# A change to a kernel

A Trainium2 kernel in Tile. Each change is traced through the code before it is run; then its result is given, and at the end why.

## The inputs

From the reference program:

~~~python
D_MODEL = 1024
BATCH = 1
SEQ = 512
DEPTH = 1
D_MIX = D_MODEL
HEAD_DIM = 64
D_RWKV = D_MIX // 2
D_NSA = D_MIX - D_RWKV
RWKV_HEADS = D_RWKV // HEAD_DIM
NSA_Q_HEADS = D_NSA // HEAD_DIM
NSA_KV_HEADS = 2
NSA_GROUP = NSA_Q_HEADS // NSA_KV_HEADS
D_KV = NSA_KV_HEADS * HEAD_DIM
LORA_W = 64
LORA_A = 64
LORA_G = 128
RWKV_SIZES = (D_RWKV, D_RWKV, D_RWKV, LORA_W, LORA_A, LORA_G)
N_RWKV_COLS = sum(RWKV_SIZES)
CMP_BLOCK = 32
CMP_STRIDE = 16
CMP_HIDDEN = 256
SEL_BLOCK = 64
SEL_TOPK = 16
WINDOW = 512
Q_BLOCK = 128
NSA_SIZES = (D_NSA, D_KV, D_KV, D_KV, D_KV, D_KV, D_KV, 3 * NSA_Q_HEADS)
N_NSA_COLS = sum(NSA_SIZES)
N_IN = N_RWKV_COLS + N_NSA_COLS
D_FF = -(-8 * D_MODEL // (3 * 256)) * 256
NORM_EPS = 1e-6
GN_EPS = 64e-5
NEG = -1e30
BIG = 1e30
DEPTH_2 = 2
MEM_LEN = 256
CONV_CH = D_MODEL // 4
CONV_WIDTH = 31
CONV_PAD = (CONV_WIDTH - 1) // 2
DIFF_HEADS = 4
DIFF_W = D_MODEL // 2
DIFF_DV = DIFF_W // DIFF_HEADS
DIFF_DH = DIFF_DV // 2
MEM_HEADS = 4
def setup_inputs(seed=0):
    out = dict(first_inputs(seed))
    for name, value in second_inputs(seed + 1).items():
        if name != "x":
            out[name + "_2"] = value
    return out
def setup_inputs(seed=0):
    import zlib
    import numpy as np
    out = dict(_drawn_inputs(seed))
    spreads = {}
    factors = {'norm1_g': 2.976,
     'rwkv_k_k': 44.72,
     'rwkv_k_a': 5.858,
     'rwkv_lnx_w': 53.248,
     'rwkv_lnx_b': 22.342,
     'nsa_pe_k': 26.89,
     'norm2_g': 10.521,
     'conv_b_2': 8.0,
     'conv_ln_g_2': 34.886,
     'conv_ln_b_2': 30.26,
     'lambda_q2_2': 4.333,
     'diff_norm_g_2': 22.869,
     'nsa_pe_v': 4.393,
     'mem_2': 4.582,
     'w_mem_kv_2': 4.281,
     'b_out_2': 4.93}
    for name, (base, spread) in spreads.items():
        noise = np.random.default_rng([zlib.crc32(name.encode()), seed]).standard_normal(out[name].shape)
        drawn = base * np.exp(spread * noise) if base else spread * noise
        out[name] = __import__('jax').numpy.asarray(drawn.astype(out[name].dtype))
    for name, factor in factors.items():
        out[name] = (out[name] * factor).astype(out[name].dtype)
    return out
~~~

## The kernel

This version passes the check below. Parts that the changes do not touch are left out, as marked.

~~~python
import math
from contextlib import ExitStack
import concourse.bass as bass
import concourse.tile as tile
from concourse import mybir
from concourse._compat import with_exitstack
F32 = mybir.dt.float32
F32R = mybir.dt.float32r
AF = mybir.ActivationFunctionType
OP = mybir.AluOpType
AX = mybir.AxisListType
PSUM = bass.MemoryType.PSUM
DRAM = bass.MemoryType.DRAM
T = 512
D = 1024
NT = T // 128
# ... lines 17 to 20 left out
             (32, 28), (46, 29), (64, 30), (91, 31), (512, None)]
def consts():
    import numpy as np
    p, t = np.arange(128)[:, None], np.arange(128)[None]
    q, x, c = p % 64, np.arange(64)[None], np.arange(512)[None]
    end = 16 * np.arange(31)[None, None] + 31 - 128 * np.arange(NT)[None, :, None] - p[:, :, None]
    hot = np.zeros((32, 1024))
    for (o0, b), (o1, _) in zip(T5_STARTS[:-1], T5_STARTS[1:]):
        hot[b, o0 + 511:o1 + 511] = 8.0
    a = [np.eye(128),
         np.full((128, 32), -0.5),
         np.where((t >= p) & (t // 64 == p // 64), -math.exp(-0.5), 0.0),
# ... lines 33 to 39 stand in the diff
    return {"k_a": cat(a), "k_b": cat(b), "k_hot": hot.astype(np.float32)}
@with_exitstack
def tile_hybrid_blocks(ctx: ExitStack, tc: tile.TileContext, I, out):
    nc = tc.nc
    dve, act, pool = nc.vector, nc.scalar, nc.gpsimd
    P = {"pin": False, "pinsp": True, "lo": dve, "cut": 1}
    class engine:
        def __init__(self, eng, key):
            self.eng, self.key = eng, key
        def __getattr__(self, op):
            def call(*a, **k):
                i = getattr(self.eng, op)(*a, **k)
                if P[self.key]:
                    tc.keep_in_program_order(i)
                return i
            return call
    pe, sp = engine(nc.tensor, "pin"), engine(nc.sync, "pinsp")
    def scope(st, name, bufs=1, **kw):
        return st.enter_context(tc.tile_pool(name=name, bufs=bufs, reuse_waits="tile", **kw))
    const = ctx.enter_context(tc.tile_pool(name="const", bufs=1))
    small = ctx.enter_context(tc.tile_pool(name="small", bufs=8))
# ... lines 61 to 69 stand in the diff
    def open_weights(st, raw, bufs, **kw):
        P["w"] = scope(st, "w", bufs, **kw)
        P["raw"] = raw
    def open_acc(st):
        P["acc"] = scope(st, "acc", 2, space=PSUM)
        P["tags"] = ["acx", "acc"]
    def acc_tile():
        P["tags"].append(P["tags"].pop(0))
        return P["acc"].tile([128, 512], F32, name="acc", tag=P["tags"][0])
    def sm(n, name, bufs=8):
        return small.tile([128, n], F32, name=name, tag=f"s{n}", bufs=bufs)
    def x_tile(name, dtype=F32):
        return xp.tile([128, 4, T], dtype, name=name, tag="x")
# ... lines 83 to 86 left out
    def toks(tt):
        return slice(tt * 128, (tt + 1) * 128)
    def xsel(X):
        return lambda k, tt: xk(X, k, toks(tt))
    def cols_of(name, vecs, dst):
        n = sum(v.shape[0] // 128 for v in vecs)
        rows = small.tile([128, 128], F32, name=name + "_rows", tag="rows", bufs=1)
        col, r = [], 0
        for v in vecs:
            k = v.shape[0] // 128
            sp.dma_start(rows[r:r + k, :], v.rearrange("(k p) -> k p", p=128))
            col.append(slice(r, r + k))
            r += k
        ps = bank("ps_cols", "pt")
        pe.transpose(ps[:, :n], rows[:n, :], ident[:n, :n])
        cols = dst.tile([128, n], F32, name=name)
        dve.tensor_copy(cols, ps[:, :n])
        return [cols[:, c] for c in col]
    def bcast_row(t, v, q=pool, pin=False):
        n = v.shape[0]
        i = q.dma_start(t, bass.AP(tensor=v.tensor, offset=v.offset, ap=[[0, 128], [1, n]]))
        if pin:
            tc.keep_in_program_order(i)
    def split_w(srcs, a, b, by_col=True, raw=None):
        if raw is None:
            raw = P["w"].tile([128, a, b], F32, name="wraw", tag="wraw", bufs=P["raw"])
        for dst, src in srcs:
            sp.dma_start(raw if dst is None else raw[:, :, dst] if by_col else raw[dst], src)
        wh = P["w"].tile([128, a, b], F32R, name="wh", tag="wh")
        wl = P["w"].tile([128, a, b], F32R, name="wl", tag="wl")
        act.copy(wh, raw)
        n = P["cut"] if P["lo"] is pool else 1
        for i in range(n):
            c = slice(i * a // n, (i + 1) * a // n)
            P["lo"].tensor_sub(wl[:, c], raw[:, c], wh[:, c].bitcast(F32))
# ... lines 122 to 126 left out
    def w_cols(w, cols):
        srcs, o = [], 0
        for c0, n in cols:
            srcs.append((slice(o, o + n), w[:, c0:c0 + n].rearrange("(k p) n -> p k n", p=128)))
            o += n
        return split_w(srcs, 8, 128)
    def fm_part(ps, wt, X, t0, t1):
        wh, wl = wt
        for k in range(8):
            mm3(ps[:, t0:t1], wh[:, k, :], wl[:, k, :], *xk(X, k, slice(t0, t1)), k == 0, k == 7)
    def fm_steps(ps, wt, X):
        wh, wl = wt
        for k in range(8):
            mm3(ps, wh[:, k, :], wl[:, k, :], *xk(X, k, slice(0, T)), k == 0, k == 7)
            if k % 2:
                yield
    def gemm_fm(w, cols, X, ntok=T):
        wt = w_cols(w, cols)
# ... lines 145 to 147 left out
    def gemm_fm_lead(jobs, X, mid=None, lo=(pool,)):
        ts, keep = [], P["lo"]
        for i, (w, cols) in enumerate(jobs):
            P["lo"] = lo[i % len(lo)]
            ts.append((acc_tile(), w_cols(w, cols)))
        P["lo"] = keep
# ... lines 154 to 158 left out
        return [ps for ps, _ in ts]
    def gemm_tm(w, k0, kt, n0, xs, evac, tail=2, rows=None, order=None, mid=None):
        ps = [acc_tile() for _ in range(NT)]
        chunks = []
        for c in order or range(0, kt, 2):
            n = min(2, kt - c)
            if rows:
                src = rows(w, k0 + c, n, slice(n0, n0 + 512))
            else:
                r0 = (k0 + c) * 128
                src = [(None, w[r0:r0 + n * 128, n0:n0 + 512].rearrange("(k p) n -> p k n", p=128))]
            chunks.append((c, n, src))
# ... lines 171 to 181 left out
        P["pin"] = mid is not None
        for tt in range(NT):
# ... lines 184 to 188 left out
    def rsqrt(o, v, n):
        pool.tensor_tensor(o, v, mhalf[:, :n], op=OP.pow)
    def half_stats(st, t, nh):
        dve.bn_stats(st[:, 6 * nh:6 * nh + 6], t[:, nh * 512:nh * 512 + 512])
    def rms_rstd(st, eps):
        mv, v, r = sm(2, "mv"), sm(1, "v"), sm(1, "r")
        dve.bn_aggr(mv, st)
        dve.scalar_tensor_tensor(v, mv[:, 0:1], mv[:, 0:1], mv[:, 1:2], op0=OP.mult, op1=OP.add)
        dve.tensor_scalar(v, v, eps, None, op0=OP.add)
        rsqrt(r, v, 1)
        return r
    def ln_inplace(t, stats, g_bc, b_bc, eps, cut=1, done=None):
        mv, v, r = sm(2, "mv"), sm(1, "v"), sm(1, "r")
        dve.bn_aggr(mv, stats)
        dve.tensor_scalar(v, mv[:, 1:2], eps, None, op0=OP.add)
        rsqrt(r, v, 1)
        for i in range(cut):
            c = slice(i * D // cut, (i + 1) * D // cut)
            dve.scalar_tensor_tensor(t[:, c], t[:, c], mv[:, 0:1], g_bc[:, c], op0=OP.subtract, op1=OP.mult)
            dve.scalar_tensor_tensor(t[:, c], t[:, c], r, b_bc[:, c], op0=OP.mult, op1=OP.add)
# ... lines 209 to 211 left out
    def to_feat(src, tt, X, a):
        TF.append(TF.pop(0))
        ps = bank("ps_t", TF[0], [128, 4, 128])
        for i in range(4):
            pe.transpose(ps[:, i, :], src[:, i * 128:(i + 1) * 128], ident)
        dh, dl = X[0][a][:, :, toks(tt)], X[1][a][:, :, toks(tt)]
        act.copy(dh, ps)
        dve.tensor_sub(dl, ps, dh.bitcast(F32))
    def stack_q(ps, e, q, bias=None):
        b, o = slice(64 * e, 64 * e + 64), slice(64 - 64 * e, 128 - 64 * e)
        if bias is None:
            act.copy(q[b], ps[b])
            dve.tensor_sub(q[o], ps[b], q[b].bitcast(F32))
        else:
            act.activation(q[b], ps[b], AF.Identity, bias=bias[b])
            dve.scalar_tensor_tensor(q[o], ps[b], bias[b], q[b].bitcast(F32), op0=OP.add, op1=OP.subtract)
    def stack_k(ps, e, kh, kl, bias=None):
        b = slice(64 * e, 64 * e + 64)
        for o in (slice(0, 64), slice(64, 128)):
            if bias is None:
                act.copy(kh[o], ps[b])
            else:
                act.activation(kh[o], ps[b], AF.Identity, bias=bias[b])
        for o in (slice(0, 64), slice(64, 128)):
            if bias is None:
                dve.tensor_sub(kl[o], ps[b], kh[b].bitcast(F32))
            else:
                dve.scalar_tensor_tensor(kl[o], ps[b], bias[b], kh[b].bitcast(F32), op0=OP.add, op1=OP.subtract)
# ... lines 240 to 249 left out
    tp = scope(stA, "mix1a", side="right")
    def tA(name, shape=None):
        return tp.tile(shape or [128, 512], F32, name=name, tag="t", bufs=8)
    def big(name, shape):
        return tp.tile(shape, F32, name=name, tag="big", bufs=5)
    misc = x_tile("misc")
    def on_all(name, v):
        t, row, one = big(name, [128, D]), misc[0:1, 0:2, :], misc[0:1, 2, 0:128]
        pool.memset(one, 1.0)
        sp.dma_start(row, v.rearrange("(o a n) -> o a n", o=1, a=2))
# ... lines 260 to 266 left out
    for tt in range(NT):
        t = big("xt", [128, D])
        sp.dma_start(t, x_in[toks(tt), :])
        xt.append(t)
        if tt == 0:
            sp.dma_start(ka, I["k_a"])
    X1 = new_x()
    junk = tA("junk", [128, 512])
    for tt in range(NT):
# ... lines 276 to 288 left out
        act.activation(dst, ps, AF.Copy, scale=omu[:, j:j + 1])
# ... lines 290 to 304 left out
        for tt in range(NT):
# ... lines 306 to 310 left out
        act.activation(k2, kf, AF.Square, scale=kkc[:, f:f + 1])
        act.activation(kr, kf, AF.Copy, scale=kkc[:, f:f + 1])
        sw, pw = tA("sw", [128, NT, 128]), bank("ps_w", "sc", [128, NT, 128])
        for tt in range(NT):
            pe.matmul(pw[:, tt, :], dwda[0:64, toks(tt)], w2s[0:64, f * 128:(f + 1) * 128], start=True, stop=True)
        dve.tensor_add(sw, pw, w0b[:, f * 128:(f + 1) * 128].unsqueeze(1).to_broadcast([128, NT, 128]))
        act.activation(sw, sw, AF.Tanh, scale=0.5)
# ... lines 318 to 327 left out
        act.activation(af, pa, AF.Tanh, bias=ha0[:, f:f + 1], scale=0.5)
# ... lines 329 to 333 left out
        for tt in range(NT):
# ... lines 335 to 337 left out
        act.activation(Ei, pl, AF.Exp, scale=-1.0)
        yield
        pi = bank("ps_i", "pt")
        for tt in range(NT):
# ... lines 342 to 375 left out
        for _ in range(3):
# ... lines 377 to 404 left out
        act.activation(sdg, sdg, AF.Tanh, scale=0.5)
        dve.tensor_scalar(sdg, sdg, 0.5, 0.5, op0=OP.mult, op1=OP.add)
    def compress(l8):
# ... lines 408 to 410 left out
        for nm in ("k", "v"):
            w1t.append(P["w"].tile([128, 4, 256], F32, name="w1t", tag="wraw", bufs=P["raw"]))
# ... lines 413 to 419 left out
    def vtk_steps():
        cols = [(slice(0, 128), nq + 896, 128), (slice(128, 280), nq + 1152, 152)]
# ... lines 422 to 430 left out
        for tt in range(NT):
# ... lines 432 to 472 left out
        for _ in range(n):
            if next(g, g) is g:
                return
    lead = gemm_fm_lead([(w_in, [(j * 128, 128)]) for j in (12, 4, 5, 6)], X1)
# ... lines 477 to 508 left out
        for _ in range((0, 0, 1, 3, 5, 9, 11, 12, 12).count(i)):
# ... lines 510 to 568 left out
    def q_load(n):
        raw, j, k4 = misc[:, n % 3, :].rearrange("p (k n) -> p k n", k=4), 1 + n // 2, n % 2 * 4
# ... lines 571 to 604 left out
    tp = scope(stC, "mix1c")
    RB = {"rg": 1, "rc": 1, "ry": 1, "ptb": 1}
    def tC(name, shape, bufs, tag=None, dtype=F32):
        return tp.tile(shape, dtype, name=name, tag=tag or name, bufs=bufs)
# ... lines 609 to 619 left out
    def nsa_compressed(j):
        bias, bc_ = tC("bias", [128, 2, T], 2), tC("bcmp", [128, NT, 2, 31], 1)
# ... lines 622 to 635 left out
        dve.tensor_reduce(m8, w, AX.X, OP.max, negate=True)
        on31 = lambda t: t.unsqueeze(3).to_broadcast([128, NT, 2, 31])
        dve.tensor_add(w, w, on31(m8))
        act.activation(w, w, AF.Exp, scale=0.125)
# ... lines 640 to 652 left out
    class nsa_unit:
        def __init__(u, j, qt, br, po):
            u.j, u.qt, u.br, u.po = j, qt, br, po
        def score(u):
            j, qt, br, n = u.j, u.qt, u.br, 128 * (u.qt + 1)
            bias = nsa[j][0]
# ... lines 659 to 762 left out
        py = rbank("ps_y", "ry", [128, 4, 64])
# ... lines 764 to 804 left out
    for c in range(8):
        tt, more = c // 2, c < 7
        seq.append((rwkv_rhs, c))
        if more:
            seq.append((rwkv_gram, c + 1, 0))
        seq.append((rwkv_solve, c))
# ... lines 811 to 813 left out
        if c % 2:
            if more:
                seq.append((rwkv_values, tt + 1))
            seq += [(rwkv_y, tt, 0), *last, (rwkv_y, tt, 1)]
        elif tt:
# ... lines 819 to 822 left out
    def q_steps(j):
        ps, ws = rbank("ps_q", "ry", [128, 512]), {}
        def split(k):
            wq = ws[k] = ws[k + 1] = tC("wq", [128, 2, 2, 128], 2, "yr", F32R)
            raw = raws[2 * j - 2 + k // 4][:, k % 4:k % 4 + 2]
            act.copy(wq[:, 0], raw)
            dve.tensor_sub(wq[:, 1], raw, wq[:, 0].bitcast(F32))
        split(0)
        for k in range(8):
# ... lines 832 to 834 left out
            mm3(ps, w[:, 0, k % 2, :], w[:, 1, k % 2, :], *xk(X1, k, slice(0, T)), k == 0, k == 7)
            if k % 4 == 3 and len(raws) < 6:
                raws.append(q_load(len(raws)))
# ... lines 838 to 844 left out
    def wout_rows(w, k, n, c):
        if k < 4:
            return [(slice(0, 128), w[k * 128:(k + n) * 128, c].rearrange("(k p) n -> p k n", p=128))]
        r = 512 + (k - 4) * 64
        return [(slice(64 * g, 64 * g + 64), w[r + 256 * g:r + 256 * g + 64 * n, c].rearrange("(k p) n -> p k n", p=64))
                for g in range(2)]
    def wout_split(c):
        raw = misc[:, 0:2, :]
        wts[c] = split_w(wout_rows(w_out, c, 2, slice(0, 512)), 2, 512, False, raw)
    def wo_part(c, tt):
# ... lines 855 to 858 left out
        for i in range(2):
            mm3(accs[tt], *xk(Y1, c + i, toks(tt)), wts[c][0][:, i, :], wts[c][1][:, i, :], c + i == 0, c + i == 7)
    def wo_steps():
        for tt in range(3):
# ... lines 863 to 865 left out
        for tt in range(3):
# ... lines 867 to 872 left out
    for j in range(4):
        po = []
        units += [nsa_unit(j, qt, br, po) for qt in QO for br in (1, 2)]
        comp.append(nsa_compressed(j))
    P["pin"] = True
    at, done = 0, 0
    def between(n=1):
# ... lines 880 to 882 left out
        if at == len(q_at) - 2:
            Y1[:] = new_x("y")
            g2s.append(tC("g2s", [128, 512], 1))
            sp.dma_start(g2s[0], I["rwkv_g2"][0])
# ... lines 887 to 892 left out
        if at in late:
# ... lines 894 to 899 left out
        if at in w_at:
            next(wgen)
    for _ in range(4):
        between()
    next(comp[0])
    for _ in range(4):
        between()
    next(comp[0])
    for i in range(34):
# ... lines 909 to 920 left out
        if i == 8:
            for h in range(4):
                sp.dma_start(skew[h], row[h:h + 1].to_broadcast([128, 1024]))
# ... lines 924 to 927 left out
    for tt in range(NT):
        pool.dma_start(y[tt], x_in[toks(tt), :])
    for _ in wgen:
# ... lines 931 to 934 left out
    cp = scope(ctx, "rows")
    def c4(name, shape=None, dtype=F32):
        return cp.tile(shape or [128, D], dtype, name=name, tag="c4", bufs=6)
    X2 = new_x()
    g2b = c4("g2b")
    bcast_row(g2b, I["norm2_g"][0])
    sts = [None] * NT
    def res_w1(nh):
        def f(tt, ps):
            h = y[tt]
            if nh == 0:
                sts[tt] = sm(12, "st")
            c = slice(nh * 512, nh * 512 + 512)
            dve.tensor_add(h[:, c], ps, h[:, c])
            half_stats(sts[tt], h, nh)
            if nh:
                r = rms_rstd(sts[tt], 1e-6)
                xn = c4("xn")
# ... lines 953 to 956 left out
    for tt in range(NT):
        wo_part(6, tt)
        res_w1(0)(tt, accs[tt])
    P["pin"] = False
# ... lines 961 to 965 left out
    def ffn(fp, up, w_down, parts, res, lead, pre=None, mid=None):
        j0 = 0
        for i, hk in enumerate(parts):
# ... lines 969 to 972 left out
            for j in range(j0, j0 + hk):
                hh, hl = (fp.tile([128, T], F32R, name=n, tag="hid", bufs=20) for n in ("hh", "hl"))
                h = up(j, lead.get(j))
                act.copy(hh, h)
                dve.tensor_sub(hl, h, hh.bitcast(F32))
                hid.append((hh, hl))
            def hsel(k, tt):
                return hid[k][0][:, toks(tt)], hid[k][1][:, toks(tt)]
# ... lines 981 to 986 left out
    lead = gemm_fm_lead([(w, [(j * 128, 128)]) for j in range(2) for w in (wg, wu)], X2, lo=(dve,))
    lead = {0: lead[0:2], 1: lead[2:4]}
    bc1 = [c4("bc") for _ in range(3)]
# ... lines 990 to 992 left out
    lay = []
    for l in range(2):
        lam0 = 0.8 - 0.6 * math.exp(-0.3 * l)
        cols = cols_of(
            f"c2{l}", [I[n + "_2"][l] for n in ("b_in", "conv_b", "conv_ln_g", "conv_ln_b")]
            + [I["conv_w_2"][l].rearrange("k c -> (k c)")], cp)
        half = [cp.tile([128, n], F32, name=f"half{n}{l}{i}") for i, n in enumerate((18, 2, 2))]
        for o, s in zip(half, (cols[0], cols[2], cols[3])):
            pool.tensor_scalar(o, s, 0.5, None, op0=OP.mult)
        lamt = c4("lamt", [128, 4, 64])
        for i, n in enumerate(("lambda_q1", "lambda_k1", "lambda_q2", "lambda_k2")):
            bcast_row(lamt[:, i, :], I[n + "_2"][l])
        ls = sm(2, "ls")
        for i in range(2):
            dve.tensor_tensor_reduce(lamt[:, 2 * i, :], lamt[:, 2 * i, :], lamt[:, 2 * i + 1, :], 1.0, 0.0,
                                     OP.mult, OP.add, ls[:, i:i + 1])
        act.activation(ls, ls, AF.Exp)
        nlam = cp.tile([128, 1], F32, name=f"nlam{l}")
        dve.scalar_tensor_tensor(nlam, ls[:, 1:2], -lam0, ls[:, 0:1], op0=OP.add, op1=OP.subtract)
# ... lines 1012 to 1018 stand in the diff
        act.activation(sg, pg, AF.Silu)
        dve.tensor_mul(sg, sg, pu)
        return sg
    def feats(tt, X):
        for a in range(2):
            to_feat(y[tt][:, 512 * a:512 * a + 512], tt, X, a)
    P["cut"] = 2
    def mid(tt, j):
        if (tt, j) in ((2, 3), (3, 2)):
            feats(tt - 2, nxt)
    def late_feats(X):
        return lambda i: feats(i + 1, X) if i in (1, 2) else None
    M = []
    def mem_feats():
        M[:] = [x_tile("mh", F32R), x_tile("ml", F32R)]
        M[:] = [m.rearrange("p a (b t) -> p (a b) t", b=2) for m in M]
        for mt in range(2):
            mr = c4("mr")
            pool.dma_start(mr, I["mem_2"][0][toks(mt), :])
            for a in range(2):
                TF.append(TF.pop(0))
                ps = bank("ps_t", TF[0], [128, 4, 128])
                for i in range(4):
                    pe.transpose(ps[:, i, :], mr[:, (4 * a + i) * 128:(4 * a + i + 1) * 128], ident)
                dh, dl = (m[:, 4 * a:4 * a + 4, toks(mt)] for m in M)
                act.copy(dh, ps)
                dve.tensor_sub(dl, ps, dh.bitcast(F32))
    def res1(i, last, nh):
        if last and nh:
            nxt[:] = new_x()
        def f(tt, ps):
            h = y[tt]
            c = slice(nh * 512, nh * 512 + 512)
            dve.tensor_add(h[:, c], ps, h[:, c])
            if last:
                if nh == 0:
                    sts[tt] = sm(12, "st"), sm(2, "sq")
# ... lines 1056 to 1059 left out
                if nh:
                    mv, v, r, s = sm(2, "mv"), sm(1, "v"), sm(1, "r"), sm(1, "s")
                    dve.tensor_add(v, sq[:, 0:1], sq[:, 1:2])
                    dve.tensor_scalar(v, v, 1.0 / D, 1e-6, op0=OP.mult, op1=OP.add)
                    dve.bn_aggr(mv, st)
                    dve.scalar_tensor_tensor(s, v, 1e-5, mv[:, 1:2], op0=OP.mult, op1=OP.add)
                    rsqrt(r, s, 1)
                    dve.scalar_tensor_tensor(h, h, mv[:, 0:1], bc1[1], op0=OP.subtract, op1=OP.mult)
                    dve.scalar_tensor_tensor(h, h, r, bc1[2], op0=OP.mult, op1=OP.add)
        return f
    with ExitStack() as st:
        fp = scope(st, "ffn1")
        ffn(fp, up1, I["ffn_w_down"][0], (8, 7, 7), res1, lead, mem_feats, mid)
    def res_ln(bc, scaled, last, nh, dst, pin=False):
        def f(tt, ps):
            h = y[tt]
            c = slice(nh * 512, nh * 512 + 512)
            if scaled:
                dve.scalar_tensor_tensor(h[:, c], h[:, c], ALPHA, ps, op0=OP.mult, op1=OP.add)
            else:
                i = dve.tensor_add(h[:, c], ps, h[:, c])
                if pin:
                    tc.keep_in_program_order(i)
            if last:
                if nh == 0:
                    sts[tt] = sm(12, "st")
                half_stats(sts[tt], h, nh)
                if nh:
                    ln_inplace(h, sts[tt], bc[0], bc[1], 1e-5, 2 if dst else 1, dst and (lambda c: dst(tt, c)))
        return f
    for l in range(2):
        X = list(nxt)
        stm = ExitStack()
# ... lines 1093 to 1133 stand in the diff
            wt = w_cols(wm, [(j * 128, 128)])
            ps = acc_tile()
            for k in range(8):
# ... lines 1137 to 1143 stand in the diff
            wh, wl = split_w([(None, wm[k4 * 128:(k4 + 4) * 128, 256:512]
                               .rearrange("(k p) n -> p k n", p=128))], 4, 256)
            for i in range(4):
                for mt in range(2):
                    mm3(pss[mt][:, 0:256], M[0][:, k4 + i, toks(mt)], M[1][:, k4 + i, toks(mt)], wh[:, i, :],
# ... lines 1149 to 1155 stand in the diff
        def v_steps():
            ps = [acc_tile() for _ in range(NT)]
            for c in range(0, 8, 2):
                wh, wl = split_w([(None, w_in2[c * 128:c * 128 + 256, 1536:2048]
                                   .rearrange("(k p) n -> p k n", p=128))], 2, 512)
                for tt in range(NT):
                    for k in range(2):
                        xh, xl = xk(X, c + k, toks(tt))
                        mm3(ps[tt], xh, xl, wh[:, k, :], wl[:, k, :], c + k == 0, c + k == 7)
                    if c == 6:
                        dve.tensor_add(vt2[:, tt, :], ps[tt], vb)
                    yield
        def head_proj(h, out):
# ... lines 1169 to 1171 left out
            for e in range(2):
                stack_k(ps, e, kt[:, 2 * e, :], kt[:, 2 * e + 1, :], bic[:, 8 + h:9 + h])
            ps, wt = acc_tile(), w_cols(w_in2, [((4 + h) * 128, 128)])
            yield from fm_steps(ps, wt, X)
            q = [lt("q", None, F32R, "q") for _ in range(2)]
            for e in range(2):
                stack_q(ps, e, q[e], bic[:, 4 + h:5 + h])
            W = c4("W", [128, 896])
# ... lines 1180 to 1182 left out
        def yk(k, s):
            return tuple(p[:, s] for p in ym[k])
        def feat_of(f, src, tag=None, dst=None):
            ps = tag("ps_t") if tag else bank("ps_t", "pt")
            for tt in range(NT):
                pe.transpose(ps[:, toks(tt)], src(tt), ident)
            if dst:
                ym[f] = [lt("ym", None, F32R, t) for t in dst]
            dh, dl = yk(f, slice(0, T))
            act.copy(dh, ps)
            dve.tensor_sub(dl, ps, dh.bitcast(F32))
        class unit:
            def __init__(u, h, qt, hd):
                u.h, u.qt, u.hd = h, qt, hd
            def score(u):
                q, kt, W = hp[u.h]
                qt, sums, es = u.qt, sm(2, "sums"), []
                for e in range(2):
                    ps = bank("ps_s", "sc")
                    scores(ps, q[e][:, toks(qt)], kt[:, 2 * e, :], kt[:, 2 * e + 1, :])
                    e_ = lt("e", tag="e")
                    nm = sm(1, "nm")
                    dve.tensor_tensor_reduce(e_, ps, W[:, 384 - 128 * qt:896 - 128 * qt], -0.125, 3e38,
                                             OP.add, OP.min, nm)
                    act.activation(e_, e_, AF.Exp, bias=nm, scale=-1.0, accum_out=sums[:, e:e + 1])
                    es.append(e_)
                rc, ra = sm(2, "rc"), sm(1, "ra")
                dve.reciprocal(rc, sums)
                dve.scalar_tensor_tensor(ra, rc[:, 1:2], nlam, sums[:, 0:1], op0=OP.mult, op1=OP.mult)
                dve.scalar_tensor_tensor(es[0], es[1], ra, es[0], op0=OP.mult, op1=OP.add)
                if qt == 0:
                    u.hd[:] = [None, sm(4, "f4"), sm(4, "ss4")]
# ... lines 1215 to 1217 left out
            def turn(u, e):
# ... lines 1219 to 1221 left out
                for k in range(NT):
                    pe.transpose(pt[:, k, :], u.e[:, toks(k)], ident)
                u.aT = lt("aT", [128, 4, 128], tag="aT")
                act.copy(u.aT, pt)
            def value(u):
# ... lines 1227 to 1230 left out
                for k in range(NT):
                    pe.matmul(u.po[:, qt, :], u.aT[:, k, :], vt2[:, k, h * 128:(h + 1) * 128],
                              start=k == 0, stop=k == NT - 1)
                jk = lt("jk", [128, 128], tag="jk")
                act.activation(jk, u.po[:, qt, :], AF.Square, accum_out=u.ss4[:, qt:qt + 1])
                if qt < NT - 1:
                    return
                v4, r4, f4 = sm(4, "v4"), sm(4, "r4"), u.f4
                dve.tensor_mul(v4, f4, f4)
                dve.tensor_mul(v4, v4, u.ss4)
                dve.tensor_scalar(v4, v4, 1.0 / 128, 1e-5, op0=OP.mult, op1=OP.add)
                rsqrt(r4, v4, 4)
                dve.tensor_mul(r4, r4, f4)
                for t in range(NT):
                    dve.scalar_tensor_tensor(mx[:, h, toks(t)], u.po[:, t, :], r4[:, t:t + 1], dng,
                                             op0=OP.mult, op1=OP.mult)
        class mem_unit:
            def __init__(u, qt):
                u.qt = qt
            def score(u):
                qt = u.qt
                u.sums = sm(4, "smem").rearrange("p (j e) -> p j e", e=2)
                u.prs, u.aT = [], []
                for e in range(2):
                    ps = bank("ps_s", "sc", [128, 2, 256])
                    for j in range(2):
                        scores(ps[:, j, :], qm[j][e][:, toks(qt)], mk[e][0][:, j, :], mk[e][1][:, j, :])
                    nm = sm(2, "nm2")
                    dve.tensor_reduce(nm, ps, AX.X, OP.max, negate=True)
                    dve.tensor_scalar(nm, nm, 0.125, None, op0=OP.mult)
                    pr = lt("pr", [128, 2, 256], tag="e")
                    for j in range(2):
                        act.activation(pr[:, j, :], ps[:, j, :], AF.Exp, bias=nm[:, j:j + 1], scale=0.125,
                                       accum_out=u.sums[:, j, e:e + 1])
                    u.prs.append(pr)
            def turn(u, e):
                pt = bank("ps_pt", "pt", [128, 2, 2, 128])
                for j in range(2):
                    for mt in range(2):
                        pe.transpose(pt[:, j, mt, :], u.prs[e][:, j, toks(mt)], ident)
                u.aT.append(lt("aT", [128, 2, 2, 128], tag="aT"))
                act.copy(u.aT[e], pt)
            def value(u):
                pm = bank("ps_pm", "po", [128, 2, 2, 64])
                for e in range(2):
                    for j in range(2):
                        c0 = (2 * j + e) * 64
                        for mt in range(2):
                            pe.matmul(pm[:, j, e, :], u.aT[e][:, j, mt, :], vm[:, mt, c0:c0 + 64],
                                      start=mt == 0, stop=mt == 1)
                rm = sm(4, "rm").rearrange("p (j e) -> p j e", e=2)
                dve.reciprocal(rm, u.sums)
                for j in range(2):
                    dve.tensor_mul(mm[j][:, u.qt, :].rearrange("p (e n) -> p e n", e=2), pm[:, j],
# ... lines 1285 to 1316 stand in the diff
            ps = gemm_fm(w_in2, [((16 + j) * 128, 128)], X)
            for e in range(2):
                stack_q(ps, e, qm[j][e], bic[:, 16 + j:17 + j])
        P["lo"] = dve
        hp = {}
        for _ in head_proj(0, hp):
            pass
        mm = [lt("mm", [128, NT, 128], tag="mm") for _ in range(2)]
        ym = {}
        bc = [c4("bc") for _ in range(2)]
        bcast_row(bc[0], I["ln1_g_2"][l])
        bcast_row(bc[1], I["ln1_b_2"][l])
        wo, accs = I["w_out_2"][l], {}
        def wo_part(nh, c, tts, ks):
# ... lines 1331 to 1335 left out
            for tt in tts:
                for k in ks:
                    first = (nh, tt) not in accs
                    if first:
                        P["tags"] = ["acc" if nh or tt < 2 else "acx"]
                        accs[nh, tt] = bank("acc", "sc") if nh and tt < 2 else acc_tile()
                    lh, ll = yk(k, toks(tt))
# ... lines 1343 to 1347 left out
        def fill_steps():
            yield from v_steps()
            P["tags"] = ["acc"]
            P["lo"] = pool
            for h in range(1, 4):
                for i, _ in enumerate(head_proj(h, hp)):
                    if h == 3 and i in (2, 5):
                        j = i // 3
                        feat_of(6 + j, lambda tt: mm[j][:, tt, :], xbank, ("mm", "mk"))
                    yield
            yield from wo_part(0, 6, (0,), (6, 7))
            Y = [x_tile("y", F32R) for _ in range(2)]
            for f in range(4):
                ym[2 + f] = [p[:, f, :] for p in Y]
            feat_of(2, lambda tt: mx[:, 0, toks(tt)], xbank)
# ... lines 1363 to 1365 left out
            feat_of(3, lambda tt: mx[:, 1, toks(tt)], xbank)
# ... lines 1367 to 1369 left out
            feat_of(4, lambda tt: mx[:, 2, toks(tt)])
# ... lines 1371 to 1375 left out
        def step(n):
            for _ in range(n):
                next(fill, None)
        units = [mem_unit(qt) for qt in range(NT)]
        for h in range(4):
            hd = []
            units += [unit(h, qt, hd) for qt in range(NT)]
        prev = late = None
        for i in range(22):
            u = units[i] if i < 20 else None
            if u:
                u.score()
# ... lines 1388 to 1403 stand in the diff
            if prev:
                prev.turn(1)
            step(1 if i < 4 else 0)
            if prev and i < 5:
                prev.value()
            if i == 12:
                bo = c4("bo")
                bcast_row(bo, I["b_out_2"][l], pin=True)
            if 14 <= i < 18:
                h = y[i - 14]
# ... lines 1414 to 1420 stand in the diff
        feat_of(5, lambda tt: mx[:, 3, toks(tt)])
        for _ in wo_part(1, 4, range(2), (4,)):
            pass
        X = new_x()
        evs = [res_ln(bc, False, True, nh, None, True) for nh in range(2)]
        for tt in range(NT):
            for nh in range(2 if tt < 2 else 1):
                for _ in wo_part(nh, 4, (tt,), (5,)):
                    pass
                evs[nh](tt, accs[nh, tt])
        for tt in (2, 3):
            for c in WO[::2]:
                for _ in wo_part(1, c, (tt,), (c, c + 1)):
# ... lines 1434 to 1437 left out
        P["tags"] = ["acx", "acc"]
        stm.close()
        wu2 = I["w_up_2"][l]
        lead = gemm_fm_lead([(wu2, [(j * 128, 128)]) for j in range(4)], X, late_feats(X))
        P["lo"] = dve
        P["pin"] = False
        bc = [c4("bc") for _ in range(2)]
        bcast_row(bc[0], I["ln2_g_2"][l])
        bcast_row(bc[1], I["ln2_b_2"][l])
        def up2(j, ld):
            ps = ld or gemm_fm(wu2, [(j * 128, 128)], X)
            h = fp.tile([128, T], F32, name="h2", tag="ft", bufs=3)
# ... lines 1450 to 1452 left out
        def store(tt, c):
            sp.dma_start(out[0][toks(tt), c], y[tt][:, c])
# ... lines 1455 to 1458 left out
        with ExitStack() as st:
            fp = scope(st, "ffn2")
            ffn(fp, up2, I["w_down_2"][l], (8, 8, 8, 8), res2, dict(enumerate(lead)),
# ... lines 1462 to 1469 left out
def kernel(**inputs):
# ... lines 1471 to 1481 left out
    out = nc.dram_tensor("out_0_dram", (1, T, D), F32, kind="ExternalOutput").ap()
# ... lines 1483 to 1486 left out
~~~

## The check

Each version is built for the chip and then run in the instruction-level simulator with its race detector on. The run must end, and the outputs must be finite and agree with the reference within bounds. A version can fail by a data race, a semaphore race, a deadlock, NaN or inf, wrong values, a read of memory that it has not written, or a refusal by the build. The simulator fills memory that was never written with NaN and refuses most reads of bytes that still belong to an earlier tile. Tile gives a tile its slot at its first write; tiles of one tag take their slots in the order in which the code first writes them, while other ready work may be reordered; a deadlock over slots is found when the kernel is built.

## Change 1, to the kernel above

~~~diff
--- before.py
+++ after.py
@@ -33,7 +33,8 @@
          p // 64 == np.arange(2)[None],
          np.concatenate([q < x, q <= x], 1),
          q < x,
-         p >= 31]
+         p >= 31,
+         p % 32 == np.arange(32)[None]]
     b = [np.where(c - 384 - p <= 0, c - 384 - p, -1e33),
          np.where(end <= 0, end, -1e33).reshape(128, -1)]
     cat = lambda v: np.concatenate([np.asarray(m, np.float32) for m in v], 1)
@@ -61,9 +62,10 @@
     wk = ctx.enter_context(tc.tile_pool(name="wk", bufs=1, space=PSUM))
     dram = ctx.enter_context(tc.tile_pool(name="dram", bufs=1, space=DRAM))
     xp = scope(ctx, "x", 8)
-    ka = const.tile([128, 483], F32, name="ka")
+    ka = const.tile([128, 515], F32, name="ka")
     ident, mhalf, tri, hones = ka[:, 0:128], ka[:, 128:160], ka[:, 160:288], ka[:, 288:290]
     gmask, nmask, gm = ka[:, 290:418], ka[:, 418:482], ka[:, 482:483]
+    quarter = ka[:, 483:515]
     PSB = {"sc": 2, "pt": 1, "po": 1}
     def bank(name, tag, shape=None):
         return wk.tile(shape or [128, 512], F32, name=name, tag=tag, bufs=PSB[tag])
@@ -1012,7 +1014,26 @@
         dng = cp.tile([128, 128], F32, name=f"dng{l}")
         bcast_row(dng, I["diff_norm_g_2"][l])
         pool.tensor_scalar(dng, dng, 1.0 - lam0, None, op0=OP.mult)
-        lay.append((*cols, *half, dng, nlam))
+        wpad = c4("wpad", [128, 2, 40])
+        pool.memset(wpad, 0.0)
+        pool.tensor_copy(wpad[:, :, 3:34], cols[4].rearrange("p (k f) -> p f k", f=2))
+        pool.tensor_copy(wpad[:, :, 39], cols[1])
+        wpd = dram.tile([256, 40], F32, name=f"wpd{l}")
+        sp.dma_start(wpd.rearrange("(f p) i -> p f i", f=2), wpad)
+        by_g = wpd.rearrange("(g c) i -> c g i", c=32)
+        wv, cbx = c4("wv", [128, 8, 36]), cp.tile([128, 8], F32, name=f"cbx{l}")
+        for q in range(4):
+            sp.dma_start(wv[32 * q:32 * q + 32], by_g[:, :, q:q + 36])
+            sp.dma_start(cbx[32 * q:32 * q + 32], by_g[:, :, 39])
+        taps = []
+        for i in range(9):
+            tp_ = c4("taps", [128, 32, 32])
+            w32 = wv.rearrange("p g m -> p (g m)")[:, 32 * i:32 * i + 32]
+            pool.tensor_mul(tp_, w32.unsqueeze(2).to_broadcast([128, 32, 32]),
+                            quarter.unsqueeze(1).to_broadcast([128, 32, 32]))
+            taps.append(dram.tile([128, 1024], F32, name=f"taps{l}{i}"))
+            sp.dma_start(taps[-1], tp_.rearrange("p a b -> p (a b)"))
+        lay.append((*cols, *half, dng, nlam, cbx, taps))
     def up1(j, ld):
         pg, pu = ld or (gemm_fm(wg, [(j * 128, 128)], X2), gemm_fm(wu, [(j * 128, 128)], X2))
         sg = fp.tile([128, T], F32, name="sg", tag="ft", bufs=3)
@@ -1093,41 +1114,27 @@
         m2 = scope(stm, "mix2")
         def lt(name, shape=None, dtype=F32, tag="l"):
             return m2.tile(shape or [128, T], dtype, name=name, tag=tag,
-                           bufs={"l": 3, "e": 5, "q": 4, "aT": 3, "mk": 5, "jk": 2, "cv": 2, "mm": 2}[tag])
-        bic, cbc, cgc, cbb, cwc, hb, hg, hbb, dng, nlam = lay[l]
+                           bufs={"l": 3, "e": 5, "q": 4, "aT": 3, "mk": 5, "jk": 1, "U": 1, "mm": 2}[tag])
+        bic, cbc, cgc, cbb, cwc, hb, hg, hbb, dng, nlam, cbx, taps = lay[l]
         w_in2 = I["w_in_2"][l]
         P["lo"] = pool
         lead = gemm_fm_lead([(w_in2, [(j * 128, 128)]) for j in (2, 0, 3, 1)], X, late_feats(X))
-        uc = [c4("uc", [128, T + 30]) for _ in range(2)]
+        ud = dram.tile([256, 4, 136], F32, name=f"ud{l}")
         for f in range(2):
-            pool.memset(uc[f][:, 0:15], 0.0)
-            pool.memset(uc[f][:, T + 15:T + 30], 0.0)
+            uc = c4("uc", [128, 4, 136])
+            pool.memset(uc, 0.0)
             sg = lt("sg")
             act.activation(sg, lead[2 * f], AF.Tanh, bias=hb[:, 2 + f:3 + f], scale=0.5)
             dve.tensor_scalar(sg, sg, 0.5, 0.5, op0=OP.mult, op1=OP.add)
-            dve.scalar_tensor_tensor(uc[f][:, 15:T + 15], lead[2 * f + 1], bic[:, f:f + 1], sg,
+            ps4, sg4 = (t.rearrange("p (a b) -> p a b", b=4) for t in (lead[2 * f + 1], sg))
+            dve.scalar_tensor_tensor(uc[:, 3, 3:131], ps4[:, :, 0], bic[:, f:f + 1], sg4[:, :, 0],
                                      op0=OP.add, op1=OP.mult)
-        cv = [lt("cv", tag="cv") for _ in range(2)]
-        def conv(f, k0, k1):
-            wc = cwc.rearrange("p (k f) -> p k f", f=2)[:, :, f]
-            for k in range(k0, k1):
-                u = uc[f][:, k:k + T]
-                if k == 0:
-                    (dve, pool)[f].tensor_scalar(cv[f], u, wc[:, 0:1], cbc[:, f:f + 1], op0=OP.mult, op1=OP.add)
-                elif f == 0:
-                    i = dve.scalar_tensor_tensor(cv[f], u, wc[:, k:k + 1], cv[f], op0=OP.mult, op1=OP.add)
-                    if k == k0:
-                        tc.keep_in_program_order(i)
-                else:
-                    m = lt("cm")
-                    i = act.mul(m, u, wc[:, k:k + 1])
-                    if k == k0:
-                        tc.keep_in_program_order(i)
-                    pool.tensor_add(cv[f], cv[f], m)
-        def conv2(k0, k1):
-            for f in range(2):
-                conv(f, k0, min(k1, 31))
-        conv2(0, 4)
+            dve.scalar_tensor_tensor(uc[:, 0:3, 4:132].rearrange("p q a -> p a q"), ps4[:, :, 1:4],
+                                     bic[:, f:f + 1], sg4[:, :, 1:4], op0=OP.add, op1=OP.mult)
+            sp.dma_start(ud[f * 128:f * 128 + 128], uc)
+        U = lt("U", [128, 8, 136], tag="U")
+        for q in range(4):
+            sp.dma_start(U[32 * q:32 * q + 32], ud.rearrange("(g c) q a -> q c g a", c=32)[q])
         wm = I["w_mem_kv_2"][l]
         mk = [[lt("mk", [128, 2, 256], F32R, "mk") for _ in range(2)] for e in range(2)]
         for j in range(2):
@@ -1137,7 +1144,6 @@
                 mm3(ps[:, 0:256], wt[0][:, k, :], wt[1][:, k, :], M[0][:, k, :], M[1][:, k, :], k == 0, k == 7)
             for e in range(2):
                 stack_k(ps[:, 0:256], e, mk[e][0][:, j, :], mk[e][1][:, j, :])
-        conv2(4, 8)
         vm = lt("vm", [128, 2, 256], tag="mk")
         pss = [acc_tile() for _ in range(2)]
         for k4 in range(0, 8, 4):
@@ -1149,7 +1155,6 @@
                         wl[:, i, :], k4 + i == 0, k4 + i == 7)
         for mt in range(2):
             act.copy(vm[:, mt, :], pss[mt][:, 0:256])
-        conv2(8, 12)
         vt2 = x_tile("vt2")
         vb = lt("vb")
         bcast_row(vb, I["b_in_2"][l][1536:2048], pin=True)
@@ -1285,32 +1290,50 @@
                                    rm[:, j, :].unsqueeze(2).to_broadcast([128, 2, 64]))
         def xbank(name, shape=None):
             return P["acc"].tile(shape or [128, 512], F32, name=name, tag="acx")
-        def conv_norm(tt):
-            pc = xbank("ps_c")
-            for f in range(2):
-                pe.transpose(pc[:, f * 128:(f + 1) * 128], cv[f][:, toks(tt)], ident)
-            st_, mv, v, r = sm(6, "st6"), sm(2, "mv"), sm(1, "v"), sm(1, "r")
-            dve.bn_stats(st_, pc[:, 0:256])
-            dve.bn_aggr(mv, st_)
-            dve.tensor_scalar(v, mv[:, 1:2], 1e-5, None, op0=OP.add)
-            rsqrt(r, v, 1)
-            z = lt("z", [128, 256])
-            dve.tensor_scalar(z, pc[:, 0:256], mv[:, 0:1], r, op0=OP.subtract, op1=OP.mult)
+        cvs, cvn = [], {}
+        def conv(i):
+            tp_ = P["w"].tile([128, 8, 128], F32, name="tp", tag="wraw", bufs=P["raw"])
+            sp.dma_start(tp_.rearrange("p a b -> p (a b)"), taps[i])
+            for n in range(8):
+                g, j = divmod(8 * i + n, 9)
+                if g % 4 == 0 and j == 0:
+                    cvs.append(xbank("ps_cv", [128, 4, 128]))
+                pe.matmul(cvs[g // 4][:, g % 4, :], tp_[:, n, :], U[:, g, j:j + 128], start=j == 0, stop=j == 8)
+                if g % 4 == 3 and j == 8:
+                    cv = cvn[g // 4] = lt("cv", [128, 4, 128])
+                    dve.tensor_add(cv, cvs[g // 4], cbx[:, g - 3:g + 1].unsqueeze(2).to_broadcast([128, 4, 128]))
+        def conv_norm():
+            z, st_ = c4("z", [128, 4, 2, 128]), sm(48, "st48", 2).rearrange("p (q h s) -> p q h s", q=4, h=2)
+            pcs = []
+            for h in range(2):
+                pc = xbank("ps_c", [128, 4, 128])
+                for g in range(4):
+                    pe.transpose(pc[:, g, :], cvn[h][:, g, :], ident)
+                pcs.append(pc.rearrange("p g (q c) -> p g q c", q=4))
+                for q in range(4):
+                    dve.bn_stats(st_[:, q, h, :], pcs[h][:, :, q, :])
+            mv, v, r = sm(8, "mv8").rearrange("p (q s) -> p q s", q=4), sm(4, "v"), sm(4, "r")
+            for q in range(4):
+                dve.bn_aggr(mv[:, q, :], st_[:, q].rearrange("p h s -> p (h s)"))
+            dve.tensor_scalar(v, mv[:, :, 1], 1e-5, None, op0=OP.add)
+            rsqrt(r, v, 4)
+            for h in range(2):
+                for q in range(4):
+                    dve.tensor_scalar(z[:, q, h, :].rearrange("p (g c) -> p g c", g=4), pcs[h][:, :, q, :], mv[:, q, 0:1], r[:, q:q + 1],
+                                      op0=OP.subtract, op1=OP.mult)
             return z
-        def conv_feat(tt, z):
-            pz = xbank("ps_z")
-            for f in range(2):
-                pe.transpose(pz[:, f * 128:(f + 1) * 128], z[:, f * 128:(f + 1) * 128], ident)
-            hu, th = lt("hu", [128, 2, 128]), lt("th", [128, 2, 128])
-            for f in range(2):
-                for o, fn in ((hu, AF.Identity), (th, AF.Tanh)):
-                    act.activation(o[:, f, :], pz[:, f * 128:(f + 1) * 128], fn, bias=hbb[:, f:f + 1],
-                                   scale=hg[:, f:f + 1])
-            dve.scalar_tensor_tensor(th, th, 1.0, hu, op0=OP.add, op1=OP.mult)
-            for f in range(2):
-                dh, dl = yk(f, toks(tt))
-                act.copy(dh, th[:, f, :])
-                dve.tensor_sub(dl, th[:, f, :], dh.bitcast(F32))
+        def conv_feat(f, z):
+            pz = xbank("ps_z", [128, 4, 128])
+            for q in range(4):
+                pe.transpose(pz[:, 3 - q, :], z[:, q, f, :], ident)
+            hu, th = lt("hu", [128, 4, 128]), lt("th", [128, 4, 128])
+            for o, fn in ((hu, AF.Identity), (th, AF.Tanh)):
+                act.activation(o, pz, fn, bias=hbb[:, f:f + 1], scale=hg[:, f:f + 1])
+            u = lt("u")
+            dve.scalar_tensor_tensor(u.rearrange("p (a q) -> p q a", q=4), th, 1.0, hu, op0=OP.add, op1=OP.mult)
+            dh, dl = yk(f, slice(0, T))
+            act.copy(dh, u)
+            dve.tensor_sub(dl, u, dh.bitcast(F32))
         qx = x_tile("qm", F32R)
         qm = [[qx[:, 2 * j + e, :] for e in range(2)] for j in range(2)]
         for j in range(2):
@@ -1388,16 +1411,16 @@
             step(1 if i > 3 and i % 2 else 2)
             if prev:
                 prev.turn(0)
-            tt, back = divmod(i - 7, 2)
-            if tt in range(4):
-                if i == 7:
+            if 1 <= i < 10:
+                conv(i - 1)
+            if i == 10:
+                z = conv_norm()
+            if i in (12, 13):
+                if i == 12:
                     cvh = c4("cvh", [128, 2, T], F32R)
                     for f in range(2):
                         ym[f] = [cvh[:, f, :], lt("ym", None, F32R, "mk")]
-                if back:
-                    conv_feat(tt, z)
-                else:
-                    z = conv_norm(tt)
+                conv_feat(i - 12, z)
             if late and i > 5:
                 late.value()
             step(1)
@@ -1414,7 +1437,6 @@
                 tc.keep_in_program_order(dve.scalar_tensor_tensor(h, h, ALPHA, bo, op0=OP.mult, op1=OP.add))
             if i == 4:
                 mx = x_tile("mx")
-            conv2(12 + 4 * i, 16 + 4 * i)
             late, prev = prev, u
         for _ in fill:
             pass
~~~

### Trace

1. Hunks in order.
   - `consts` and `ka`: 32 more columns, seen as `quarter = ka[:, 483:515]`.
   - Layer setup: `wpad`, `wv` and nine `taps` tiles in tag "c4" (six slots), DRAM tiles `wpd{l}` and `taps{l}{i}`, and `cbx`.
   - Mix2 head: tag "cv" removed, "jk" cut to 1, "U" added; the tap loop is replaced by `uc`, DRAM `ud` and SBUF `U`.
   - Two `conv2` calls removed.
   - `conv`, `conv_norm`, `conv_feat` rewritten: PSUM tag "acx" through `xbank`, SBUF tag "wraw" through `P["w"]`.
   - Unit loop: `conv(i - 1)` for i = 1..9, `conv_norm` at 10, `conv_feat` at 12 and 13; the last `conv2` removed.

2. Constants. The old width is 483; the appended `p % 32 == np.arange(32)[None]` is [128, 32], giving 515. `quarter` is written by the `sp.dma_start(ka, I["k_a"])` in the first stage, long before use. The shape declared for `k_a` is in left-out lines.

3. Do the taps sit at the right index? `uc` row 3 holds t = 4a at column 3 + a, and row q < 3 holds t = 4a + 1 + q at column 4 + a. Both give t + 15 = 4m + q for column m. Output t = 4a + qo needs k = 4j + q - qo. `wv[32q + c, g, m]` is `wpad` index q + m, that is k + 3, so m = 4j + 3 - qo. The M groups therefore run in reverse phase, and `pz[:, 3 - q, :]` undoes that. The largest index is 3 + 35 = 38, a zero; the bias is at 39. The 8 groups of 36 weights make 288 = 9 x 32, and 36 / 4 = 9 agrees with `divmod(8 * i + n, 9)`. The arithmetic holds.

4. Unwritten bytes? `pool.memset(wpad, 0.0)` and `pool.memset(uc, 0.0)` cover what the later writes skip. Four q DMAs fill the 128 partitions of `wv`, `cbx` and `U`. The 4-byte runs of `by_g[:, :, 39]` cost one descriptor per element, which the Trainium skill's DMA page describes as slow, not as illegal.

5. Do six "c4" slots suffice? In setup `bc1` holds three; `lamt`, `wpad`, `wv` and `taps` pass through the rest, with only `wv` long-lived. In mix2, `bc` holds two. Fill calls number 4 per trip for i = 0..3, then 3 on even and 2 on odd trips. With 16 calls in `v_steps` and 8 yields visible per `head_proj`, `W` of head 2 is written near call 33 (i = 10) and of head 3 near call 41 (i = 13, in the step after `conv_feat(1, z)`). At i = 12 the live tiles are two `bc`, `W2`, `z`, `cvh`, `bo`: six. `z` is free before `W3`. It fits exactly, as far as printed lines show.

6. Do the new operands suit their engines? Pool ops touch SBUF only (`tensor_mul` on `w32` and `quarter`). The PSUM reads are by ACT and DVE with one PSUM tensor each. Each `cvs` slice is a 128-column fp32 group, four to a 2 KiB bank. `start=j == 0` clears the bank's bits only once the earlier group has stopped, so no open sum is lost; this agrees with the PSUM page of the Trainium skill on groups sharing a bank.

7. When does the first `xbank` tile get its slot? Pool "acc" is `scope(st, "acc", 2, space=PSUM)`, so tag "acx" has two slots and "acc" two. The four banks of `PSB` make up the other half of the eight. `v_steps` opens with `ps = [acc_tile() for _ in range(NT)]`: four tiles. The alternating list `["acx", "acc"]` must be in force, since four live tiles cannot fit in two "acc" slots. `P["tags"] = ["acc"]` comes only after `yield from v_steps()`. So the V projection owns both "acx" slots.

8. Run the loop. At i = 0 the steps are 2 + 1 + 1 = 4 calls: c = 0 for tt = 0..3, which writes all four `ps` for the first time. At i = 1 `step(2)` makes calls 5 and 6 (c = 2, tt = 0 and 1). Then `if 1 <= i < 10: conv(i - 1)` runs `conv(0)`: n = 0, g = 0, j = 0, `cvs.append(xbank("ps_cv", ...))` and a matmul into it. This is a third "acx" tile. Both earlier ones are released by `dve.tensor_add(vt2[:, tt, :], ps[tt], vb)` under `if c == 6`, which is calls 13 to 16, at i = 3. Those adds need the c = 4 and c = 6 matmuls, all later in the code than `conv(0)`. In the removed code `xbank` was first met at i = 7, after all 16 calls.

9. Could the PE take the later V matmuls first? The `engine` wrapper keeps `pe` instructions in program order when `P["pin"]` is set. `gemm_tm` sets `P["pin"] = mid is not None`, `ffn` of the first block gets `mid`, and the reset `P["pin"] = False` stands only after `lead = gemm_fm_lead(... late_feats(X))` near the end of the mix2 trip. That reset has a purpose only if pinning is on in mix2. Whether a left-out line clears it earlier is not visible, though no printed mix2 line does. With pinning, `conv(0)` waits for an "acx" slot, the slot waits for the V sums, and these stand behind `conv(0)` on the PE: a cycle.

10. Without pinning, is there still a hold? `conv` loads `tp_` in "wraw", the tag from which `split_w` takes the raw rows of V. SP DMAs are kept in program order while `"pinsp"` is True, its initial value; in any case tiles of one tag take their slots in the order in which the code first writes them. `conv(0)` and `conv(1)` keep their `tp_` until their matmuls can run, while the raw tiles of c = 4 (call 9) and c = 6 (call 13) come after them in the same tag. With two raw slots that closes a second cycle; the value given to `open_weights` is left out. With three or more slots and free PE order the schedule could go through.

11. Middle and last trips: `conv(4)` ends g = 3 at n = 3 (block 35) and opens `cvs[1]` at block 36; `conv(8)` ends at block 71. `conv_norm` then takes two "acx" tiles and `conv_feat` takes `pz`, with their earlier holders finished. Only the early trips collide.

12. Weighing: indices, masks, DRAM round trips and "c4" slots close. The remaining fault is the order of `conv(0)` against the V projection, which holds both "acx" banks until i = 3. With the PE pinned, as the printed setters indicate, no schedule satisfies it. The forecast is a slot deadlock found while the kernel is built, before any value could be wrong.

Verdict before the run: it deadlocks (chance of passing: 12 in 100).

### Result

The version deadlocked.

~~~text
DeadlockException: Deadlock detected!
Tile wraw_7939 (needed by I-7940, InstDMACopy from kernel.py::52) is waiting for a slot of tag 'wraw' (without tag= or offset=, a tile's tag is its name) of pool 'w' (bufs=2); all of that tag's slots are held by tp_7783, tp_7874.
Tile ps_cv_7785 (needed by I-7786, InstMatmult from kernel.py::52) is waiting for a slot of tag 'acx' of pool 'acc' (bufs=2); all of that tag's slots are held by acc_7702, acc_7704.
If the tiles on a line above must be live at the same time, raise bufs= for their tag or give some of them another tag.
  line 1505, in kernel: with tile.TileContext(nc, schedule_with_timeline_sim=True) as tc:
~~~

## Trying a fix

Steps 8 to 10 found it: `acc_7702` and `acc_7704` are V sums holding "acx" against `ps_cv_7785`, and `tp_7783` and `tp_7874` hold both "wraw" slots against `wraw_7939`. The nine `conv` calls must start after V's sixteenth call, at i = 4, yet finish before `conv_norm`.

~~~diff
--- before.py
+++ after.py
@@ -1412,6 +1412,7 @@
             if prev:
                 prev.turn(0)
-            if 1 <= i < 10:
-                conv(i - 1)
+            if 4 <= i < 10:
+                for cb in range((i - 4) * 3 // 2, (i - 3) * 3 // 2):
+                    conv(cb)
             if i == 10:
                 z = conv_norm()
~~~

Trips 0 to 3 make all sixteen V calls, so both "acx" tiles have their releasing adds before `conv(0)`. Trips 4 to 9 make 1, 2, 1, 2, 1, 2 calls, nine in all, and `conv_norm` stays at 10, leaving the "c4" lifetimes of step 5 unchanged. Two `cv` tiles fit the three "l" slots once `vb` is done. The risk is a hidden fault behind the deadlock: the exact six "c4" slots, the strided `bn_stats`, or a left-out use of a tag. Chance of passing: 66 in 100.

The patched version passed the check.

The run confirms that the start at i = 4 clears both waits and that the later trips fit their slots; the patched version was not run on a chip. It cures the fault by moving `conv` out of trips 1 to 3, where it stood among the V steps. "must start after V's sixteenth call" is too strong: one freed "acx" slot serves `conv(0)`, and call 13 or 14, at i = 3, frees one.

## Why change 1 failed

A tile waits for a slot of its tag, as the message says, and the holder must be able to finish without that tile. Here the c = 6 load of V waits for a `tp_` to be released, the `tp_` matmuls wait for "acx", and "acx" waits for the V sums that need c = 6. Before the change the tap loop used neither tag, and `xbank` was first met at i = 7.

On a chip. The build stops while the instructions are being ordered, so no program exists and nothing reaches a chip.

The trace in hindsight. Steps 7, 8 and 10 decided it. Step 10 is false in saying that the raw tiles of c = 4 and c = 6 "come after them": call 9 falls before `conv(1)` in trip i = 2, so c = 4 lies between the two, and only c = 6 follows both.

Step 5 is false in "8 yields visible per `head_proj`": one `yield from fm_steps(ps, wt, X)` is printed there, which gives 4; the others lie in left-out lines, so its later call positions rest on a guess.

Step 9's pinned PE was inferred past left-out lines, and the message neither shows nor needs it, though the try counts that step among those that found the fault. The first result settles step 10's doubt, since "wraw" has bufs=2. The patched version shows that the six "c4" slots of step 5 suffice.

To carry over. When a change puts work that takes tiles between generator steps, count the steps and list, per tag, the tiles requested in code order. Check whether a holder of a slot waits, directly or through the holders of another tag, for a later tile of its own tag.
